# A change to a kernel

A Trainium2 kernel in raw Bass. Each change is traced through the code before it is run; then its result is given, and at the end why.

## The inputs

From the reference program:

~~~python
D_MODEL = 2048
BATCH = 1
SEQ = 256
DEPTH = 1
D_FF = 5504
SSD_D_INNER = 2048
SSD_HEAD_DIM = 64
SSD_HEADS = SSD_D_INNER // SSD_HEAD_DIM
SSD_GROUPS = 4
SSD_HEADS_PER_GROUP = SSD_HEADS // SSD_GROUPS
SSD_STATE = 128
SSD_CONV = 4
SSD_CHUNK = 128
SSD_CONV_DIM = SSD_D_INNER + 2 * SSD_GROUPS * SSD_STATE
S5_WIDTH = 1024
S5_GROUP_SIZE = 16
S5_GROUPS = S5_WIDTH // S5_GROUP_SIZE
S5_STATE = 64
OFF_XBC = SSD_D_INNER
OFF_DT = OFF_XBC + SSD_CONV_DIM
OFF_U = OFF_DT + SSD_HEADS
OFF_GATES = OFF_U + S5_WIDTH
IN_COLS = OFF_GATES + 2 * D_MODEL
N_ADA = 9
EPS = 1e-6
kernel_name = "hybrid_ssd_s5_gated_macaron_block"
~~~

The reference program's inputs, by name, type and shape:

~~~text
x: float32 [1, 256, 2048]
c: float32 [1, 2048]
w_ada: float32 [1, 2048, 18432]
b_ada: float32 [1, 18432]
norm_ffn1: float32 [1, 2048]
w_ffn1_in: float32 [1, 2048, 11008]
w_ffn1_out: float32 [1, 5504, 2048]
norm_mix: float32 [1, 2048]
w_in: float32 [1, 2048, 10272]
conv_w: float32 [1, 4, 3072]
conv_b: float32 [1, 3072]
dt_bias: float32 [1, 32]
a_log: float32 [1, 32]
d_ssd: float32 [1, 32]
ssd_norm_w: float32 [1, 2048]
w_a_proj: float32 [1, 2048, 2048]
s5_lambda_re: float32 [1, 64, 64]
s5_lambda_im: float32 [1, 64, 64]
s5_b_re: float32 [1, 64, 64, 16]
s5_b_im: float32 [1, 64, 64, 16]
s5_c_re: float32 [1, 64, 16, 64]
s5_c_im: float32 [1, 64, 16, 64]
s5_d: float32 [1, 64, 16]
s5_log_dt: float32 [1, 64]
w_b_glu: float32 [1, 1024, 4096]
w_out: float32 [1, 2048, 2048]
norm_ffn2: float32 [1, 2048]
w_ffn2_in: float32 [1, 2048, 11008]
w_ffn2_out: float32 [1, 5504, 2048]
norm_final: float32 [2048]
~~~

## The kernel

This version passes the check below. Parts that the changes do not touch are left out, as marked.

~~~python
from contextlib import ExitStack
import concourse.bass as bass
from concourse import mybir
F32 = mybir.dt.float32
F32R = mybir.dt.float32r
ACT = mybir.ActivationFunctionType
ALU = mybir.AluOpType
P = 128
D = 2048
S = 256
FF = 5504
NT = D // P
FT = FF // P
HEADS, HD, GROUPS, NST = 32, 64, 4, 128
# ... lines 15 to 21 left out
U = 1024
UT = U // P
S5G, S5I, S5P = 64, 16, 64
ST = S5G * S5P // P
OFF_GATES = OFF_U + U
EPS = 1e-6
# ... lines 28 to 33 stand in the diff
PI_C = TWO_PI - PI_A - PI_B
ROUND = 1.5 * 2.0 ** 23
# ... lines 36 to 46 stand in the diff
            self.chunks = [4, 4, 3, 3, 3, 3]
        elif k_tiles == 23:
            self.chunks = [4, 4, 4, 4, 4, 3]
        assert sum(self.chunks) == k_tiles
        self.slabs = n
        self.stream = [("w", 0, s) for s in range(n)]
        for s in range(n):
# ... lines 54 to 59 stand in the diff
def plan():
# ... lines 61 to 73 stand in the diff
            Phase("out", wout, 0, FT - FF1, 2, "resid", "ff", ada, gate=gate, row=FF1 * P, last=(n == 2),
# ... lines 75 to 81 stand in the diff
           ("gemm", Phase("z", "w_in", 0, NT, 2, "silu", "h", False, side="s5")),
           ("s5_end", None),
           ("gemm", Phase("gate_a", "w_in", OFF_GATES, NT, 2, "sig_a", "h", True, side="ssd")),
# ... lines 85 to 91 stand in the diff
class Run:
    def __init__(self):
        self.n = self.m = self.q = self.c = self.p = self.pt = 0
def build(nc, a):
    steps = plan()
    with ExitStack() as ctx:
# ... lines 98 to 100 left out
        def at(name, offset, shape, dt=F32):
            size = 4
            for s in shape[1:]:
                size *= s
            assert offset + size <= 53120 * 4, (name, offset + size)
            return nc.alloc_sbuf_tensor_at(name, shape, dt, offset=base + offset)
        def small(name, shape, dt=F32):
            size = 4
            for s in shape[1:]:
                size *= s
            size = (size + 31) // 32 * 32
            t = at(name, 200 * K + small_base[0], shape, dt)
            small_base[0] += size
            return t
        K = 1024
        xT = at("xT", 0, [P, NT, S])
        hs = at("hs", 16 * K, [P, NT, 2, S], F32R)
        raw = at("raw", 48 * K, [P, RING, 4, COLS])
        whi = at("whi", 80 * K, [P, SPLIT, 4, COLS], F32R)
        wlo = at("wlo", 96 * K, [P, SPLIT, 4, COLS], F32R)
        R = 112 * K
        W = R + 48 * K
        ffs = at("ffs", R, [P, FT - FF1, 2, S], F32R)
        xw = at("xw", R + 48 * K, [P, NT, S])
# ... lines 125 to 159 left out
        T = R + 80 * K
        sil = at("sil", T, [P, 2, S])
        prod = at("prod", T + 2 * K, [P, 2, S])
        half = at("half", W + 12 * K, [P, 2, COLS])
        gated = at("gated", T, [P, 2, COLS])
        sq = at("sq", T, [P, 4, S])
        acc = at("acc", T + 4 * K, [P, COLS])
        var = at("var", T + 6 * K, [P, S])
# ... lines 168 to 174 stand in the diff
        gm = small("gm", [P, 3, NT])
        hg = small("hg", [P, 3, NT])
        pv = small("pv", [P, 4, P])
        ident = small("ident", [P, P])
        ones = small("ones", [P, P])
        tri = small("tri", [P, P])
        cact = small("cact", [P, NT])
# ... lines 182 to 186 left out
        hb = small("hb", [P, 4, HEADS])
        ldt = small("ldt", [P, S5G])
# ... lines 189 to 192 left out
        ecs = small("ecs", [P, 2, HEADS])
        dta = small("dta", [P, 2, HEADS])
        dtb = small("dtb", [P, 2, HEADS])
# ... lines 196 to 201 stand in the diff
        gps = ctx.enter_context(nc.psum_tensor("gps", [P, 2, 4, S], F32))
        mps = ctx.enter_context(nc.psum_tensor("mps", [P, 4, 512], F32))
# ... lines 204 to 207 left out
        B_ADA = pv[:, 2:4, :].rearrange("p a b -> p (a b)")[:, 0:9 * NT]
        LAM_IM = pv[:, 3, 16:48]
        NORMS = [N_FFN1, N_MIX, N_FFN2]
        sems = {}
        def sem(name):
            if name not in sems:
                sems[name] = ctx.enter_context(nc.semaphore(name))
            return sems[name]
        def landed(slot):
            return sem(f"slab_landed{slot}")
        def psum_free(b):
            return sem(f"outputs_read{b}")
        raw_used, hi_ready, slab_done = sem("slab_used"), sem("hi_ready"), sem("slab_multiplied")
# ... lines 221 to 223 left out
        def mm(pe, out, lhsT, rhs, start, stop):
            return pe.matmul(out, lhsT, rhs, start=start, stop=stop, skip_group_check=True)
        @block.sync
        def _(sync):
# ... lines 228 to 267 stand in the diff
                    def body(i, narrow=False):
                        for pos, (what, g, s) in enumerate(ph.stream):
                            n = r.n + i * per + pos
# ... lines 271 to 294 left out
                elif kind == "final":
# ... lines 296 to 302 left out
                    sync.dma_start(out_t[:, 0, most:D], xout[:, 0, most:D]).then_inc(sem("out_written"), 16)
                    sync.wait_ge(sem("out_rest1"), 1)
                    sync.dma_start(out_t[:, 1, most:D], xout[:, 1, most:D]).then_inc(sem("out_written"), 16)
                    sync.wait_ge(sem("out_written"), 64)
        @block.gpsimd
        def _(pool):
            def mask(t, pattern, base, mult, op, fill):
                pool.affine_select(out=t, in_=t, compare_op=op, fill=fill, base=base, pattern=pattern,
                                   channel_multiplier=mult).then_inc(sem("mask_step"), 1)
# ... lines 312 to 317 stand in the diff
            pool.wait_ge(sem("mask_step"), 5)
            mask(ident[:, :], [[-1, P]], 0, 1, ALU.not_equal, 1.0)
            mask(tri[:, :], [[1, P]], 0, -1, ALU.is_ge, 0.0)
            mask(maskc[:, 0, :], [[-16, 8]], 0, 1, ALU.is_ge, 0.0)
            pool.wait_ge(sem("mask_step"), 8)
            mask(maskc[:, 0, :], [[16, 8]], 15, -1, ALU.is_ge, 0.0)
            pool.wait_ge(sem("mask_step"), 9)
            for half in range(2):
                pool.memset(maskc[64 * half:64 * half + 64, 1, :], 0.0).then_inc(sem("mask_step"), 1)
            for half in range(2):
                pool.memset(maskb[64 * half:64 * half + 64, half:half + 1], 1.0).then_inc(sem("mask_step"), 1)
            pool.wait_ge(sem("mask_step"), 13)
            pool.tensor_scalar(maskc[:, 1, :], maskc[:, 0, :], -1.0, None, ALU.mult).then_inc(sem("mask_step"), 1)
            pool.wait_ge(sem("mask_step"), 14)
            by_pair = maskc[:, :, :].rearrange("p r (j g) -> p r j g", g=2)
            pool.tensor_tensor(pairs[:, :, :], by_pair[:, :, 0, :], by_pair[:, :, 1, :], ALU.add
                               ).then_inc(sem("mask_step"), 1)
            pool.wait_ge(sem("mask_step"), 15)
            pool.tensor_tensor(pairs[:, :, :], pairs[:, :, :], by_pair[:, :, 2, :], ALU.add).then_inc(sem("mask_step"), 1)
            pool.wait_ge(sem("mask_step"), 16)
            pool.tensor_tensor(pairs[:, :, :], pairs[:, :, :], by_pair[:, :, 3, :], ALU.add).then_inc(sem("masks"), 1)
            def link(ins):
                ins.then_inc(sem("pool_step"), 1)
                chain[0] += 1
                pool.wait_ge(sem("pool_step"), chain[0])
# ... lines 343 to 350 left out
            pool.wait_ge(sem("h_lo"), NT)
# ... lines 352 to 360 left out
            pool.wait_ge(sem("heads_in"), 64)
# ... lines 362 to 428 left out
                pool.wait_ge(sem("ada_done"), 10 + n * 12 // 16)
# ... lines 430 to 446 left out
            pool.tensor_copy(tick[:, 0:1], ones[:, 0:1]).then_inc(sem("s5_constants"), 1)
            pool.wait_ge(sem("h_ready"), NT + 1)
            pool.dma_start(x_kept, xT[:, :, :].rearrange("p t s -> p (t s)")).then_inc(sem("x_saved"), 16)
            pool.wait_ge(sem("h_lo"), 2 * NT)
# ... lines 451 to 459 left out
            pool.wait_ge(sem("prod_free"), 1 + (FT + 3) // 4 + D // (COLS // 2))
            pool.dma_start(xT[:, :, :].rearrange("p t s -> p (t s)"), x_kept).then_inc(sem("x_back"), 16)
        @block.scalar
        def _(act):
            r = Run()
            def hi(lap, pos, m, mpos):
                act.wait_ge(landed(pos % RING), lap * 32 + 32)
                if not (isinstance(m, int) and m < SPLIT):
# ... lines 468 to 473 stand in the diff
            act.activation(cact[:, :], C_IN, ACT.Silu).then_inc(sem("c_act"), 1)
            for t in range(4):
# ... lines 476 to 482 stand in the diff
                m += 2 * ph.slabs * ph.bodies
            def first_slab(ph, s):
                n0, m0 = starts[id(ph)]
                hi(n0 // RING, s, m0 + s, s)
            def first_two(ph, i=None, side=iter(())):
                n0, m0 = starts[id(ph)]
                per = len(ph.stream)
                for s in range(2):
                    if i is None:
                        hi(n0 // RING, s, m0 + s, s)
                    else:
                        hi(n0 // RING + (i + 1) * (per // RING), s, m0 + (i + 1) * 2 * ph.slabs + s, s)
                    next(side, None)
# ... lines 496 to 499 left out
            def squares(ph, n, q):
                act.wait_ge(psum_free(n % 2), q)
                act.activation(sq[:, :, :], xT[:, 4 * n:4 * n + 4, :], ACT.Square, scale=D ** -0.5
                               ).then_inc(sem("squares"), 1)
# ... lines 504 to 511 left out
                                   ).then_inc(sem("squares"), 1)
# ... lines 513 to 517 left out
            def evacuate(ph, i, g, m_end, q):
# ... lines 519 to 540 left out
                elif ph.evac in ("copy", "silu", "sig_a", "sig_b"):
# ... lines 542 to 549 left out
                    dst, f = {"copy": (ub, ACT.Copy), "silu": (zb, ACT.Silu), "sig_a": (ga, ACT.Sigmoid),
                              "sig_b": (gb, ACT.Sigmoid)}[ph.evac]
                    act.activation(dst[:, bass.ds(8 * i + 4 * g, 4), :], out, f).then_inc(psum_free(b), 1)
# ... lines 553 to 561 stand in the diff
                def body(i, nxt):
# ... lines 563 to 598 left out
                body(ph.bodies - 1, following)
# ... lines 600 to 623 stand in the diff
                def copy_mats(k):
                    act.wait_ge(sem("s5_turned"), k + 1)
                    act.activation((mats[0] if k < 4 else mats_new)[:, k % 4].rearrange("p m c -> p (m c)"),
                                   mps[:, k % 2, :], ACT.Copy).then_inc(sem("s5_mats"), 1)
                act.wait_ge(sem("wdt_in"), 16)
                act.activation(wdth[:, :, :], wdt[:, :, :], ACT.Copy).then_inc(sem("wdt_hi"), 1)
# ... lines 630 to 633 left out
                act.activation(hb[:, 3, :], hb[:, 0, :], ACT.Exp).then_inc(sem("a_exp"), 1)
# ... lines 635 to 693 left out
            def split():
# ... lines 695 to 699 left out
                act.activation(hs[:, :, 0, :], xbc[:, 0:NT, :], ACT.Copy).then_inc(sem("y_hi"), 1)
                act.activation(ybs[:, :, 0, :], ub[:, :, :], ACT.Copy).then_inc(sem("y_hi"), 1)
            def final():
                most = 3 * D // 4
                act.wait_ge(sem("sum_squares"), 4)
                act.activation(rs_tok[:, :], mps[:, 2, 0:2], ACT.Sqrt, bias=eps[:, :]).then_inc(sem("deviation"), 1)
# ... lines 706 to 711 left out
            todo = list(weights)
# ... lines 713 to 724 stand in the diff
                    act.wait_ge(sem("s5_logdt"), 1)
                    act.activation(sp[:, 0, :], sp[:, 1, :], ACT.Exp).then_inc(sem("s5_dt"), 1)
                elif kind == "s5_sines":
# ... lines 728 to 730 left out
                    act.activation(sp[:, 7, :], sp[:, 3, :], ACT.Sin, scale=0.5).then_inc(sem("s5_sines"), 1)
# ... lines 732 to 742 left out
        def _(dve):
            r = Run()
            chain = [0]
            def link(ins):
                ins.then_inc(sem("vector_step"), 1)
                chain[0] += 1
                dve.wait_ge(sem("vector_step"), chain[0])
            def lo(lap, pos, m, mpos):
                for n, h in enumerate((slice(0, 2), slice(2, 4))):
                    dve.wait_ge(hi_ready, 2 * m + n + 1)
# ... lines 753 to 776 stand in the diff
                                  ).then_inc(sem("ada_done"), 1)
# ... lines 778 to 790 stand in the diff
                m += 2 * ph.slabs * ph.bodies
            def first_slab(ph, s):
                n0, m0 = starts[id(ph)]
                lo(n0 // RING, s, m0 + s, s)
            def first_two(ph, i=None, side=iter(()), between=None):
                n0, m0 = starts[id(ph)]
                per = len(ph.stream)
                for s in range(2):
                    if s == 1 and between is not None:
                        multiply(*between)
                    if i is None:
                        lo(n0 // RING, s, m0 + s, s)
                    else:
                        lo(n0 // RING + (i + 1) * (per // RING), s, m0 + (i + 1) * 2 * ph.slabs + s, s)
                    next(side, None)
# ... lines 806 to 812 left out
            def evacuate(ph, i, g, m_end, q):
# ... lines 814 to 823 left out
                elif ph.evac == "resid":
# ... lines 825 to 829 left out
                    gate = hg[:, ph.gate, :]
# ... lines 831 to 848 left out
                elif ph.evac == "conv":
                    dve.wait_ge(slab_done, m_end)
                    for op in range(4 * KW):
# ... lines 852 to 862 left out
                        ins.then_inc(sem("conv_step") if op < 15 else psum_free(b), 1)
                elif ph.evac == "mul_a":
                    dve.wait_ge(slab_done, m_end)
                    g_t = ga[:, bass.ds(8 * i + 4 * g, 4), :]
# ... lines 867 to 878 stand in the diff
                                      ).then_inc(sem("prod_free"), 1)
            def gemm(ph, following, side, after_norm):
                n0, m0 = starts[id(ph)]
                per, mper = len(ph.stream), 2 * ph.slabs
                for b in range(2):
                    if r.q:
                        dve.wait_ge(psum_free(b), r.q)
                if r.p:
                    dve.wait_ge(sem("prod_free"), r.p + 1)
                if ph.evac == "resid" and ph.gate is not None:
                    dve.wait_ge(sem("ada_done"), r.c)
                    if ph.gate == 1:
                        dve.wait_ge(sem("x_back"), 16)
                def body(i, nxt):
                    for g in range(2):
                        for pos, (what, gg, s) in enumerate(ph.stream):
                            lap = n0 // RING + i * (per // RING) + pos // RING
                            first = gg == 1 and s < 2
# ... lines 897 to 904 left out
                        if g == 1:
                            between = (ph, m0 + i * mper + 2 * ph.slabs, r.q + i + 1) if ph.evac == "pair" else None
# ... lines 907 to 928 left out
                r.c += ph.ada * ph.bodies
                r.p += {"pair": ph.bodies, "glu": 2 * ph.bodies}.get(ph.evac, 0)
# ... lines 931 to 949 stand in the diff
                def low(f):
                    dve.wait_ge(sem("h_hi"), NT * k + f + 1)
                    dve.scalar_tensor_tensor(out=hs[:, f, 1, :], in0=xw[:, f, :],
# ... lines 953 to 965 stand in the diff
                most = 3 * D // 4
                dve.wait_ge(sem("deviation"), 4)
                dve.reciprocal(rs_tok[:, :], rs_tok[:, :]).then_inc(sem("rs_tok"), 1)
# ... lines 969 to 1102 left out
            def s5():
# ... lines 1104 to 1107 left out
                for k in range(UT):
# ... lines 1109 to 1142 left out
                    dve.scalar_tensor_tensor(out=rs[:, :], in0=ub[:, k, :], scalar=S5_D[:, k:k + 1],
                                             in1=mps[:, 0, 0:S], op0=ALU.mult, op1=ALU.add).then_inc(sem("s5_y"), 1)
# ... lines 1145 to 1151 left out
                                  ).then_inc(sem("y_lo"), 1)
            todo = list(weights)
# ... lines 1154 to 1162 stand in the diff
                        dve.wait_ge(sem("ada_done"), r.c)
                        gates(ph.gate)
                    gemm(ph, todo[0] if todo else None, sides.get(ph.side, iter(())), after_norm)
                    after_norm = False
                elif kind == "s5_reciprocals":
# ... lines 1168 to 1171 left out
                    dve.reciprocal(sp[:, 13, :], sp[:, 13, :]).then_inc(sem("s5_recips"), 1)
# ... lines 1173 to 1181 left out
                    final()
        @block.tensor
# ... lines 1184 to 1193 stand in the diff
            for j in range(4):
                ins = pe.transpose(mps[:, 0, P * j:P * j + P], rows[:, j, :], ident[:, :])
            ins.then_inc(sem("rows_turned"), 1)
            pe.wait_ge(sem("x_in"), 16)
            for t in range(4):
                if t >= 2:
                    pe.wait_ge(sem("x_ready"), t - 1)
                for j in range(4):
                    for c in range(2):
                        f = 4 * t + j
                        ins = pe.transpose(gps[:, t % 2, j, P * c:P * c + P], xin[:, c, P * f:P * f + P], ident[:, :])
                ins.then_inc(sem("x_turned"), 1)
# ... lines 1206 to 1221 stand in the diff
                for j in range(4):
                    if n == 3:
                        pe.wait_ge(sem("squares"), squares_of(k, 4 + j))
                    if k < 3:
                        ins = mm(pe, mps[:, 2, 0:S], ones[:, :], sq[:, j, :], n + j == 0, n + j == 6)
                    else:
                        for c in range(2):
                            ins = mm(pe, mps[:, 2, c:c + 1], sq[:, j, P * c:P * c + P], ones[:, 0:1],
                                     n + j + c == 0, n + j == 6)
                if n == 3:
                    ins.then_inc(sem("sum_squares"), 1)
# ... lines 1233 to 1241 left out
            def gemm(ph, n0, m0, side, after_norm):
# ... lines 1243 to 1252 left out
                def slab_pair_by_tile(g, s, mp, k0):
                    for k in range(ph.chunks[s]):
                        pe.wait_ge(sem("h_lo"), NT * (norms[0] - 1) + k0 + k + 1)
                        for c in range(2):
                            tok = slice(P * c, P * c + P)
                            out = gps[:, g, 2 * c:2 * c + 2, :].rearrange("p h s -> p (h s)")
                            hi, lo = whi[:, mp % SPLIT, k, :], wlo[:, mp % SPLIT, k, :]
# ... lines 1260 to 1266 left out
                        pe.wait_ge(sem("h_lo"), NT * (norms[0] - 1) + k0 + k + 1)
# ... lines 1268 to 1324 left out
                                parts = (slab_pair_by_tile if ph.evac == "pair" else slab_plain_by_tile)(g, s, mp, k0)
# ... lines 1326 to 1360 left out
                owed[0] = 0
                if ph.evac == "pair":
# ... lines 1363 to 1377 stand in the diff
                        pe.wait_ge(sem("s5_blocks"), k + 1)
                        if k >= 2:
# ... lines 1380 to 1390 left out
                for c in range(2):
                    tok = slice(P * c, P * c + P)
# ... lines 1393 to 1434 left out
                        pe.wait_ge(sem("ada_done"), r.c)
# ... lines 1436 to 1453 left out
                        pe.wait_ge(sem("ada_done"), c_start + i)
# ... lines 1455 to 1483 left out
                    pe.wait_ge(sem("ada_done"), r.c)
# ... lines 1485 to 1513 left out
                            yield
                        s5_bu(k + 1)
# ... lines 1516 to 1526 stand in the diff
                elif kind == "gemm":
                    gemm(ph, n, m, sides.get(ph.side, iter(())), after_norm)
                    after_norm = False
# ... lines 1530 to 1557 left out
~~~

## The check

Each version is built for the chip and then run in the instruction-level simulator with its race detector on. The run must end, and the outputs must be finite and agree with the reference within bounds. A version can fail by a data race, a semaphore race, a deadlock, NaN or inf, wrong values, a read of memory that it has not written, or a refusal by the build. The simulator fills memory that was never written with NaN and refuses most reads of bytes that still belong to an earlier tile.

## Change 1, to the kernel above

~~~diff
--- before.py
+++ after.py
@@ -28,6 +28,8 @@
 COLS = 512
 RING = 4
 SPLIT = 2
+PRE = 7
+PRE_CHUNKS = (0, 4, 1, 5, 2, 6, 3, 7)
 FF1 = 20
 TWO_PI = 6.283185307179586
 PI_A, PI_B = 6.28125, 0.0019350051879882812
@@ -36,11 +38,11 @@
 PI_IN = 3.1415925
 class Phase:
     def __init__(self, name, weight, col, k_tiles, bodies, evac, moving, ada=False, pair=0, row=0,
-                 narrow=False, start=0, gate=None, last=False, side=False, q0=0, norm=None):
+                 narrow=False, start=0, gate=None, last=False, side=False, q0=0, norm=None, early=False):
         self.name, self.weight, self.col, self.bodies, self.evac = name, weight, col, bodies, evac
         self.moving, self.ada, self.pair, self.row, self.narrow = moving, ada, pair, row, narrow
         self.start, self.gate, self.last, self.side, self.q0 = start, gate, last, side, q0
-        self.norm = norm
+        self.norm, self.early = norm, early
         n = 6 if k_tiles > 16 else (k_tiles + 3) // 4
         self.chunks = [4] * n
         if k_tiles == 20:
@@ -54,6 +56,8 @@
             self.stream.append(("w", 1, s))
             if ada:
                 self.stream += [("ada", 0, t) for t in range(4) if t * min(n, 4) // 4 == s]
+        if early:
+            self.stream = [("w", g, s) for s in range(n) for g in range(2)]
         at = [k for k, (what, _, _) in enumerate(self.stream) if what == "ada"]
         self.back = [0] + [at[t] - at[t - 1] for t in range(1, 4)] if ada else []
         assert len(self.stream) % RING == 0 and n % SPLIT == 0
@@ -61,13 +65,14 @@
     def ffn(n, gate):
         win, wout = f"w_ffn{n}_in", f"w_ffn{n}_out"
         ada = n == 1
-        first = [Phase("in", win, 0, NT, 1, "pair", "h", True, pair=FF),
+        first = [Phase("in", win, 0, NT, 1, "pair", "h", False, pair=FF, early=True),
                  Phase("in", win, COLS, NT, FF1 // 4 - 1, "pair", "h", True, pair=FF, start=4)] if ada else [
-            Phase("in", win, 0, NT, 4, "pair", "h", True, pair=FF),
-            Phase("in", win, 4 * COLS, NT, FF1 // 4 - 4, "pair", "h", False, pair=FF, start=16)]
+            Phase("in", win, 0, NT, 3, "pair", "h", True, pair=FF),
+            Phase("in", win, 3 * COLS, NT, FF1 // 4 - 3, "pair", "h", False, pair=FF, start=12)]
         steps = [("gemm", first[0])]
+        steps += [("gemm", first[1])] + [("s5_step", None)] * ada
+        steps += [("gemm", Phase("out", wout, 0, FF1, 2, "resid", "ff", ada, gate=gate))]
         steps += [("s5_sines", None), ("s5_reciprocals", None)] * ada
-        steps += [("gemm", first[1]), ("gemm", Phase("out", wout, 0, FF1, 2, "resid", "ff", ada, gate=gate))]
         steps += [("gemm", p) for p in (
             Phase("in", win, FF1 * P, NT, (FT - FF1) // 4, "pair", "h", ada, pair=FF),
             Phase("in", win, (FT - 3) * P, NT, 1, "pair", "h", ada, pair=FF, start=FT - 3 - FF1, narrow=True),
@@ -75,7 +80,7 @@
                   norm=1 if n == 1 else 3))]
         return steps
     return (
-        [("prologue", None), ("norm", 0), ("s5_step", None)] + ffn(1, 0) + [("norm", 1)]
+        [("prologue", None)] + ffn(1, 0) + [("norm", 1)]
         + [("gemm", Phase("u", "w_in", OFF_U, NT, 1, "copy", "h", True, side="u")),
            ("u_end", None),
            ("gemm", Phase("xbc", "w_in", OFF_XBC, NT, 3, "conv", "h", False, side="s5")),
@@ -85,7 +90,8 @@
            ("gemm", Phase("gate_b", "w_in", OFF_GATES + D, NT, 2, "sig_b", "h", True, side="ssd", last=True)),
            ("split", None),
            ("gemm", Phase("a_proj", "w_a_proj", 0, NT, 2, "mul_a", "h", True)),
-           ("gemm", Phase("b_glu", "w_b_glu", 0, U // P, 4, "glu", "yb", False, pair=D)),
+           ("gemm", Phase("b_glu", "w_b_glu", 0, U // P, 2, "glu", "yb", False, pair=D)),
+           ("gemm", Phase("b_glu", "w_b_glu", 2 * COLS, U // P, 2, "glu", "yb", True, pair=D, q0=2)),
            ("gemm", Phase("w_out", "w_out", 0, NT, 2, "resid", "h", True, gate=1, norm=2)),
            ("norm", 2)] + ffn(2, 2) + [("final", None)]
     )
@@ -168,7 +174,9 @@
         rs = at("rs", T + 7 * K, [P, S])
         xin = at("xin", R, [P, 2, D])
         rows = at("rows", R + 16 * K, [P, 4, P])
-        ones_i = at("ones_i", R + 18 * K, [P, P])
+        pre = [at(f"pre{j}", o, [P, 4, COLS]) for j, o in enumerate(
+            (R + 20 * K, R + 28 * K, R + 36 * K, R + 64 * K, R + 72 * K, R, R + 8 * K))]
+        part = [at("part0", T, [P, COLS]), at("part1", T + 4 * K, [P, COLS])]
         xout = at("xout", 16 * K, [P, 2, D])
         xg = at("xg", R + 64 * K, [P, NT, S])
         mods = small("mods", [P, 9 * NT])
@@ -196,6 +204,7 @@
         tick = small("tick", [P, 8])
         rs_tok = small("rs_tok", [P, 2])
         eps = small("eps", [P, 1])
+        sel = small("sel", [P, 1])
         assert small_base[0] <= 53120 * 4 - 200 * K
         x_kept = nc.dram_tensor("x_kept", (P, NT * S), F32, kind="Internal").ap()
         rot_kept = nc.dram_tensor("rot_kept", (UT, P, 2, 4, S), F32, kind="Internal").ap()
@@ -228,40 +237,33 @@
             r = Run()
             x_t = a["x"][0].rearrange("(c p) d -> p c d", p=P)
             sync.dma_start(xin[:, :, :], x_t).then_inc(sem("x_in"), 16)
-            vec_list = [("c", a["c"][0], 0, 0), ("n1", a["norm_ffn1"][0], 16, 0), ("nm", a["norm_mix"][0], 32, 0),
-                        ("n2", a["norm_ffn2"][0], 48, 0), ("nf", a["norm_final"], 64, 0),
-                        ("sn", a["ssd_norm_w"][0], 80, 0), ("cb", a["conv_b"][0], 96, 0),
-                        ("sd", a["s5_d"][0].rearrange("g i -> (g i)"), 120, 0),
-                        ("cw", a["conv_w"][0].rearrange("k c -> (k c)"), 0, 1),
-                        ("lr", a["s5_lambda_re"][0].rearrange("g p -> (g p)"), 96, 1),
-                        ("b1", a["b_ada"][0][0:P * P], 0, 2), ("b2", a["b_ada"][0][P * P:], 0, 3),
-                        ("li", a["s5_lambda_im"][0].rearrange("g p -> (g p)"), 16, 3),
-                        ("pad", a["b_ada"][0][0:80 * P], 48, 3)]
-            for _, v, row, tile in vec_list:
-                v = v.rearrange("(t p) -> t p", p=P)
-                sync.dma_start(rows[row:row + v.shape[0], tile, :], v).then_inc(sem("rows_in"), 16)
-            for j, name in enumerate(("a_log", "dt_bias", "d_ssd")):
-                sync.dma_start(hb[:, j, :], a[name][0:1, :].broadcast_to([P, HEADS])).then_inc(sem("heads_in"), 16)
-            sync.dma_start(ldt[:, :], a["s5_log_dt"][0:1, :].broadcast_to([P, S5G])).then_inc(sem("heads_in"), 16)
-            def slab(n, pos, src_parts, by_tensor=None):
-                if by_tensor is not None:
-                    sync.wait_ge(sem("ada_products"), by_tensor)
-                elif not (isinstance(n, int) and n < RING):
+            def slab(n, pos, src_parts):
+                if not (isinstance(n, int) and n < RING):
                     sync.wait_ge(raw_used, n - (RING - 1))
                 for dst, src in src_parts:
                     sync.dma_start(dst, src).then_inc(landed(pos % RING), 32 // len(src_parts))
             ada = a["w_ada"][0].rearrange("(k p) n -> p k n", p=P)
-            def ada_slab(n, pos, c, s, by_tensor=None):
-                slab(n, pos, [(raw[:, pos % RING, :, :], ada[:, 4 * s:4 * s + 4, bass.ds(c * COLS, COLS)])], by_tensor)
+            def ada_slab(n, pos, c, s):
+                slab(n, pos, [(raw[:, pos % RING, :, :], ada[:, 4 * s:4 * s + 4, bass.ds(c * COLS, COLS)])])
             for kind, ph in steps:
                 if kind == "prologue":
-                    for s in range(4):
-                        ada_slab(s, s, 0, s)
-                    with sync.Fori(1, 8) as i:
-                        for s in range(4):
-                            ada_slab(i * 4 + s, s, i, s, i if s == 0 else None)
-                    sync.wait_ge(sem("ada_products"), 8)
-                    r.n, r.c = 32, 8
+                    w_in = a["w_ffn1_in"][0].rearrange("(k p) n -> p k n", p=P)
+                    for q, c in enumerate(PRE_CHUNKS):
+                        for t in range(4):
+                            n = 4 * q + t
+                            if n >= PRE:
+                                sync.wait_ge(sem("pre_used"), n - (PRE - 1))
+                            elif n >= PRE - 2:
+                                sync.wait_ge(sem("x_turned"), 4)
+                            sync.dma_start(pre[n % PRE][:, :, :], ada[:, 4 * t:4 * t + 4, c * COLS:(c + 1) * COLS]
+                                           ).then_inc(sem(f"pre_landed{n % PRE}"), 16)
+                        for s in {2: (0,), 4: (1,), 6: (2, 3)}.get(q, ()):
+                            for g in range(2):
+                                slab(2 * s + g, 2 * s + g, [(raw[:, (2 * s + g) % RING, :, :],
+                                                             w_in[:, 4 * s:4 * s + 4, g * FF:g * FF + COLS])])
+                    r.c = 8
+                elif kind == "gemm" and ph.early:
+                    r.n += len(ph.stream)
                 elif kind == "gemm":
                     w = a[ph.weight][0][ph.row:ph.row + sum(ph.chunks) * P, :].rearrange("(k p) n -> p k n", p=P)
                     per = len(ph.stream)
@@ -312,6 +314,11 @@
             pool.memset(ident[:, :], 0.0).then_inc(sem("mask_step"), 1)
             pool.memset(ones[:, :], 1.0).then_inc(sem("mask_step"), 1)
             pool.memset(eps[:, :], EPS).then_inc(sem("eps_set"), 1)
+            pool.memset(sel[:, :], 0.0).then_inc(sem("sel_set"), 1)
+            pool.wait_ge(sem("sel_set"), 1)
+            for j in range(4):
+                pool.memset(sel[32 * j:32 * j + 1, :], 1.0).then_inc(sem("sel_set"), 1)
+            pool.wait_ge(sem("sel_set"), 5)
             pool.memset(tri[:, :], 1.0).then_inc(sem("mask_step"), 1)
             pool.memset(maskb[:, :], 0.0).then_inc(sem("mask_step"), 1)
             pool.memset(maskc[:, :, :], 1.0).then_inc(sem("mask_step"), 1)
@@ -468,6 +475,21 @@
                     act.wait_ge(slab_done, m - (SPLIT - 1))
                 for h in (slice(0, 2), slice(2, 4)):
                     act.activation(whi[:, mpos % SPLIT, h, :], raw[:, pos % RING, h, :], ACT.Copy).then_inc(hi_ready, 1)
+            vec_list = [("c", a["c"][0], 0, 0), ("n1", a["norm_ffn1"][0], 16, 0), ("nm", a["norm_mix"][0], 32, 0),
+                        ("n2", a["norm_ffn2"][0], 48, 0), ("nf", a["norm_final"], 64, 0),
+                        ("sn", a["ssd_norm_w"][0], 80, 0), ("cb", a["conv_b"][0], 96, 0),
+                        ("sd", a["s5_d"][0].rearrange("g i -> (g i)"), 120, 0),
+                        ("cw", a["conv_w"][0].rearrange("k c -> (k c)"), 0, 1),
+                        ("lr", a["s5_lambda_re"][0].rearrange("g p -> (g p)"), 96, 1),
+                        ("b1", a["b_ada"][0][0:P * P], 0, 2), ("b2", a["b_ada"][0][P * P:], 0, 3),
+                        ("li", a["s5_lambda_im"][0].rearrange("g p -> (g p)"), 16, 3),
+                        ("pad", a["b_ada"][0][0:80 * P], 48, 3)]
+            for _, v, row, tile in vec_list:
+                v = v.rearrange("(t p) -> t p", p=P)
+                act.dma_start(rows[row:row + v.shape[0], tile, :], v).then_inc(sem("rows_in"), 16)
+            for j, name in enumerate(("a_log", "dt_bias", "d_ssd")):
+                act.dma_start(hb[:, j, :], a[name][0:1, :].broadcast_to([P, HEADS])).then_inc(sem("heads_in"), 16)
+            act.dma_start(ldt[:, :], a["s5_log_dt"][0:1, :].broadcast_to([P, S5G])).then_inc(sem("heads_in"), 16)
             act.wait_ge(sem("rows_turned"), 1)
             act.activation(pv[:, :, :].rearrange("p a b -> p (a b)"), mps[:, 0, :], ACT.Copy).then_inc(sem("vectors"), 1)
             act.wait_ge(sem("vectors"), 1)
@@ -476,7 +498,7 @@
                 act.wait_ge(sem("x_turned"), t + 1)
                 act.activation(xT[:, 4 * t:4 * t + 4, :], gps[:, t % 2, :, :], ACT.Copy).then_inc(sem("x_ready"), 1)
             weights = [ph for kind, ph in steps if kind == "gemm"]
-            starts, n, m = {}, 32, 0
+            starts, n, m = {}, 0, 0
             for ph in weights:
                 starts[id(ph)] = (n, m)
                 n += len(ph.stream) * ph.bodies
@@ -553,9 +575,14 @@
                 elif ph.evac == "glu":
                     act.wait_ge(sem("prod_free"), r.p + i * 2 + g + 1)
                     act.activation(sil[:, :, :], out[:, 2:4, :], ACT.Sigmoid).then_inc(sem("silu_ready"), 1)
-                    act.wait_ge(sem("merged"), i * 2 + g + 1)
-                    act.activation(hs[:, bass.ds(4 * i + 2 * g, 2), 0, :], prod[:, :, :], ACT.Copy
+                    act.wait_ge(sem("merged"), (ph.q0 + i) * 2 + g + 1)
+                    act.activation(hs[:, bass.ds(4 * (ph.q0 + i) + 2 * g, 2), 0, :], prod[:, :, :], ACT.Copy
                                    ).then_inc(sem("ff_hi"), 1)
+            def early(ph, following):
+                evacuate(ph, 0, 0, 7, 1)
+                first_two(following)
+                evacuate(ph, 0, 1, 8, 1)
+                r.q = r.p = r.pt = 1
             def gemm(ph, following, side, after_norm):
                 n0, m0 = starts[id(ph)]
                 per, mper = len(ph.stream), 2 * ph.slabs
@@ -600,24 +627,40 @@
                 r.q += ph.bodies
                 r.p += {"pair": ph.bodies, "glu": 2 * ph.bodies}.get(ph.evac, 0)
                 r.pt += ph.bodies * (ph.evac == "pair")
+            def tile_hi(k, f):
+                act.wait_ge(sem("h_ready"), NT * k + f + 1)
+                act.activation(hs[:, f, 0, :], xw[:, f, :], ACT.Identity,
+                               bias=mods[:, 48 * k + f:48 * k + f + 1]).then_inc(sem("h_hi"), 1)
+            def prologue():
+                def chunk(q):
+                    act.wait_ge(sem("pre_used"), 4 * q + 4)
+                    if q >= 2:
+                        act.wait_ge(sem("ada_sum"), q - 1)
+                    act.activation(part[q % 2][:, :], mps[:, q % 2, :], ACT.Copy).then_inc(sem("ada_rows"), 1)
+                act.wait_ge(sem("x_ready"), 4)
+                for t in range(4):
+                    act.activation(xw[:, 4 * t:4 * t + 4, :], xT[:, 4 * t:4 * t + 4, :], ACT.Square,
+                                   scale=D ** -0.5).then_inc(sem("squares"), 1)
+                chunk(0)
+                act.wait_ge(sem("eps_set"), 1)
+                act.wait_ge(sem("sum_squares"), 1)
+                act.activation(rs[:, :], mps[:, 2, 0:S], ACT.Sqrt, bias=eps[:, :]).then_inc(sem("deviation"), 1)
+                for p in range(4):
+                    if p:
+                        chunk(2 * p)
+                        for n in ((4, 5, 6, 7) if p == 3 else (2 * p - 2, 2 * p - 1)):
+                            hi(n // RING, n, n, n)
+                    chunk(2 * p + 1)
+                    for f in range(4 * p, 4 * p + 4):
+                        tile_hi(0, f)
             def norm(k, following):
-                if k == 0:
-                    act.wait_ge(sem("x_ready"), 4)
-                    for t in range(4):
-                        act.activation(xw[:, 4 * t:4 * t + 4, :], xT[:, 4 * t:4 * t + 4, :], ACT.Square,
-                                       scale=D ** -0.5).then_inc(sem("squares"), 1)
-                    first_slab(following, 0)
-                    act.wait_ge(sem("eps_set"), 1)
-                else:
-                    act.wait_ge(slab_done, r.m)
+                act.wait_ge(slab_done, r.m)
                 act.wait_ge(sem("sum_squares"), k + 1)
                 act.activation(rs[:, :], mps[:, 2, 0:S], ACT.Sqrt, bias=eps[:, :]).then_inc(sem("deviation"), 1)
                 first_slab(following, 1)
                 for t in range(4):
                     for f in range(4 * t, 4 * t + 4):
-                        act.wait_ge(sem("h_ready"), NT * k + f + 1)
-                        act.activation(hs[:, f, 0, :], xw[:, f, :], ACT.Identity,
-                                       bias=mods[:, 48 * k + f:48 * k + f + 1]).then_inc(sem("h_hi"), 1)
+                        tile_hi(k, f)
                     if t in (1, 2):
                         first_slab(following, t + 1)
             def u_side():
@@ -713,12 +756,17 @@
             sides = {"u": u_side(), "s5": s5(), "ssd": ssd()}
             after_norm = False
             for kind, ph in steps:
-                if kind == "norm":
+                if kind == "prologue":
+                    prologue()
+                elif kind == "norm":
                     norm(ph, todo[0])
                     after_norm = True
                 elif kind == "gemm":
                     todo.pop(0)
-                    gemm(ph, todo[0] if todo else None, sides.get(ph.side, iter(())), after_norm)
+                    if ph.early:
+                        early(ph, todo[0])
+                    else:
+                        gemm(ph, todo[0] if todo else None, sides.get(ph.side, iter(())), after_norm)
                     after_norm = False
                     r.m += 2 * ph.slabs * ph.bodies
                 elif kind == "s5_step":
@@ -753,24 +801,24 @@
                     ins = dve.tensor_tensor(wlo[:, mpos % SPLIT, h, :], raw[:, pos % RING, h, :],
                                             whi[:, mpos % SPLIT, h, :].bitcast(F32), ALU.subtract)
                 ins.then_inc(raw_used, 1)
-            def ada_slab(lap, pos, c, s, back, first=0):
+            def ada_slab(lap, pos, c, s, back):
                 dve.wait_ge(landed(pos % RING), lap * 32 + 32)
                 for k in range(4):
                     kk = 4 * s + k
                     w = raw[:, pos % RING, k, :]
-                    if kk == first:
+                    if kk == 0:
                         ins = dve.tensor_scalar(acc[:, :], w, cact[:, kk:kk + 1], None, ALU.mult)
                     else:
                         if k:
-                            dve.wait_ge(sem("ada_step"), c * 12 + 3 * s + k)
+                            dve.wait_ge(sem("ada_step"), (c - 8) * 12 + 3 * s + k)
                         else:
                             dve.wait_ge(raw_used, lap * RING + pos % RING + 1 - back)
                         ins = dve.scalar_tensor_tensor(out=acc[:, :], in0=w, scalar=cact[:, kk:kk + 1], in1=acc[:, :],
                                                        op0=ALU.mult, op1=ALU.add)
                     if k < 3:
-                        ins.then_inc(sem("ada_step"), 4 if first and kk == first else 1)
+                        ins.then_inc(sem("ada_step"), 1)
                     else:
-                        ins.then_inc(raw_used, 2 if first and s == 1 else 1)
+                        ins.then_inc(raw_used, 1)
             def ada_end(c):
                 dve.wait_ge(sem("ada_sum"), c + 1)
                 dve.tensor_tensor(mods[:, bass.ds(4 * c, 4)], mps[:, 3, 0:4], B_ADA[:, bass.ds(4 * c, 4)], ALU.add
@@ -778,13 +826,9 @@
             dve.wait_ge(sem("masks"), 1)
             dve.wait_ge(sem("c_act"), 1)
             dve.memset(prod[:, :, :], 0.0).then_inc(sem("prod_free"), 1)
-            with dve.Fori(0, 8) as i:
-                for s in range(1, 4):
-                    ada_slab(i, s, i, s, 1, first=4)
-                ada_end(i)
             r.c = 8
             weights = [ph for kind, ph in steps if kind == "gemm"]
-            starts, n, m = {}, 32, 0
+            starts, n, m = {}, 0, 0
             for ph in weights:
                 starts[id(ph)] = (n, m)
                 n += len(ph.stream) * ph.bodies
@@ -867,12 +911,12 @@
                     dve.tensor_tensor(g_t, out, g_t, ALU.mult).then_inc(psum_free(b), 1)
                 elif ph.evac == "glu":
                     p = r.p + i * 2 + g
-                    t = bass.ds(4 * i + 2 * g, 2)
-                    dve.wait_ge(sem("silu_ready"), i * 2 + g + 1)
+                    t = bass.ds(4 * (ph.q0 + i) + 2 * g, 2)
+                    dve.wait_ge(sem("silu_ready"), (ph.q0 + i) * 2 + g + 1)
                     dve.tensor_tensor(prod[:, :, :], sil[:, :, :], out[:, 0:2, :], ALU.mult).then_inc(psum_free(b), 1)
                     dve.wait_ge(psum_free(b), q)
                     dve.tensor_tensor(prod[:, :, :], prod[:, :, :], gb[:, t, :], ALU.mult).then_inc(sem("p_b"), 1)
-                    dve.wait_ge(sem("p_b"), i * 2 + g + 1)
+                    dve.wait_ge(sem("p_b"), (ph.q0 + i) * 2 + g + 1)
                     dve.tensor_tensor(prod[:, :, :], prod[:, :, :], ga[:, t, :], ALU.add).then_inc(sem("merged"), 1)
                     dve.wait_ge(sem("ff_hi"), p + 1)
                     dve.tensor_tensor(hs[:, t, 1, :], prod[:, :, :], hs[:, t, 0, :].bitcast(F32), ALU.subtract
@@ -931,19 +975,7 @@
             def gates(k):
                 link(dve.tensor_scalar(hg[:, k, :], mods[:, 16 * (3 * k + 2):16 * (3 * k + 3)],
                                        1.0 if k == 1 else 0.5, None, ALU.mult))
-            def norm(k, following):
-                dve.wait_ge(sem("ada_done"), r.c)
-                for b in range(2):
-                    if r.q:
-                        dve.wait_ge(psum_free(b), r.q)
-                link(dve.tensor_scalar(gm[:, k, :], mods[:, 16 * (3 * k + 1):16 * (3 * k + 2)], 1.0, None, ALU.add))
-                link(dve.tensor_tensor(gm[:, k, :], gm[:, k, :], NORMS[k], ALU.mult))
-                if k == 0:
-                    first_slab(following, 0)
-                elif k == 1:
-                    dve.wait_ge(sem("s5_constants"), 1)
-                dve.wait_ge(sem("deviation"), k + 1)
-                link(dve.reciprocal(rs[:, :], rs[:, :]))
+            def tiles(k, t):
                 def scaled(f):
                     dve.scalar_tensor_tensor(out=xw[:, f, :], in0=xT[:, f, :], scalar=gm[:, k, f:f + 1],
                                              in1=rs[:, :], op0=ALU.mult, op1=ALU.mult).then_inc(sem("h_ready"), 1)
@@ -953,13 +985,48 @@
                                              scalar=mods[:, 48 * k + f:48 * k + f + 1],
                                              in1=hs[:, f, 0, :].bitcast(F32), op0=ALU.add, op1=ALU.subtract
                                              ).then_inc(sem("h_lo"), 1)
+                for f in range(4 * t, 4 * t + 4):
+                    scaled(f)
+                    if f % 4 >= 2:
+                        low(f - 2)
+                low(4 * t + 2)
+                low(4 * t + 3)
+            def prologue():
+                def chunk(q):
+                    c = PRE_CHUNKS[q]
+                    dve.wait_ge(sem("ada_sum"), q + 1)
+                    dve.tensor_tensor(mods[:, 4 * c:4 * c + 4], mps[:, 3, 0:4], B_ADA[:, 4 * c:4 * c + 4], ALU.add
+                                      ).then_inc(sem("ada_done"), 1)
+                chunk(0)
+                dve.wait_ge(sem("deviation"), 1)
+                link(dve.reciprocal(rs[:, :], rs[:, :]))
+                for p in range(4):
+                    if p:
+                        chunk(2 * p)
+                        for n in ((4, 5, 6, 7) if p == 3 else (2 * p - 2, 2 * p - 1)):
+                            lo(n // RING, n, n, n)
+                    chunk(2 * p + 1)
+                    dve.wait_ge(sem("ada_done"), 2 * p + 2)
+                    four = slice(4 * p, 4 * p + 4)
+                    link(dve.tensor_scalar(gm[:, 0, four], mods[:, NT + 4 * p:NT + 4 * p + 4], 1.0, None, ALU.add))
+                    link(dve.tensor_tensor(gm[:, 0, four], gm[:, 0, four], NORMS[0][:, four], ALU.mult))
+                    tiles(0, p)
+            def early(ph, following):
+                first_two(following, between=(ph, 8, 1))
+                evacuate(ph, 0, 1, 8, 1)
+                r.q = r.p = 1
+            def norm(k, following):
+                dve.wait_ge(sem("ada_done"), r.c)
+                for b in range(2):
+                    dve.wait_ge(psum_free(b), r.q)
+                link(dve.tensor_scalar(gm[:, k, :], mods[:, 16 * (3 * k + 1):16 * (3 * k + 2)], 1.0, None, ALU.add))
+                link(dve.tensor_tensor(gm[:, k, :], gm[:, k, :], NORMS[k], ALU.mult))
+                if k == 1:
+                    dve.wait_ge(sem("s5_constants"), 1)
+                dve.wait_ge(sem("deviation"), k + 1)
+                link(dve.reciprocal(rs[:, :], rs[:, :]))
                 for t in range(4):
-                    for f in range(4 * t, 4 * t + 4):
-                        scaled(f)
-                        if f % 4 >= 2:
-                            low(f - 2)
-                    low(4 * t + 2)
-                    low(4 * t + 3)
+                    tiles(k, t)
                     if t < 3:
                         first_slab(following, t + 1)
             def final():
@@ -1154,9 +1221,14 @@
             sides = {"u": u_side(), "s5": s5(), "ssd": ssd()}
             after_norm = False
             for kind, ph in steps:
-                if kind == "norm":
+                if kind == "prologue":
+                    prologue()
+                elif kind == "norm":
                     norm(ph, todo[0])
                     after_norm = True
+                elif kind == "gemm" and ph.early:
+                    todo.pop(0)
+                    early(ph, todo[0])
                 elif kind == "gemm":
                     todo.pop(0)
                     if ph.evac == "resid" and ph.row == 0:
@@ -1184,10 +1256,10 @@
         def _(pe):
             r = Run()
             owed, ff_from = [0], [0]
-            def ada_end(c, used, fresh=True):
+            def ada_end(c, used):
                 pe.wait_ge(raw_used, used)
                 for j in range(4):
-                    ins = mm(pe, mps[:, 3, j:j + 1], acc[:, P * j:P * j + P], ones[:, 0:1], fresh and j == 0, True)
+                    ins = mm(pe, mps[:, 3, j:j + 1], acc[:, P * j:P * j + P], ones[:, 0:1], j == 0, True)
                 ins.then_inc(sem("ada_sum"), 1)
             pe.wait_ge(sem("masks"), 1)
             pe.wait_ge(sem("rows_in"), 14 * 16)
@@ -1206,16 +1278,55 @@
             pe.wait_ge(sem("x_ready"), 4)
             pe.wait_ge(sem("vectors"), 1)
             pe.wait_ge(sem("c_act"), 1)
-            with pe.Fori(0, 8) as i:
-                pe.wait_ge(sem("ada_done"), i)
-                pe.wait_ge(landed(0), i * 32 + 32)
-                for k in range(4):
+            pe.wait_ge(sem("sel_set"), 5)
+            def prologue():
+                def products(q):
+                    if q >= 2:
+                        pe.wait_ge(sem("ada_rows"), q - 1)
+                    for t in range(4):
+                        n = 4 * q + t
+                        pe.wait_ge(sem(f"pre_landed{n % PRE}"), 16 * (n // PRE) + 16)
+                        for j in range(4):
+                            ins = mm(pe, mps[32 * j:32 * j + 32, q % 2, :],
+                                     cact[:, 4 * t + j:4 * t + j + 1].broadcast_to([P, 32]),
+                                     pre[n % PRE][:, j, :], t == 0, t == 3)
+                        ins.then_inc(sem("pre_used"), 1)
+                def total(q):
+                    pe.wait_ge(sem("ada_rows"), q + 1)
+                    if q:
+                        pe.wait_ge(sem("ada_done"), q)
                     for j in range(4):
-                        ins = mm(pe, mps[:, 3, j:j + 1], raw[:, 0, k, P * j:P * j + P], cact[:, k:k + 1],
-                                 k + j == 0, False)
-                ins.then_inc(sem("ada_products"), 1)
-                ada_end(i, i * RING + RING, fresh=False)
-            r.c = 8
+                        ins = mm(pe, mps[:, 3, j:j + 1], part[q % 2][:, P * j:P * j + P], sel[:, :], j == 0, True)
+                    ins.then_inc(sem("ada_sum"), 1)
+                def early_slabs(s):
+                    for g in range(2):
+                        n = 2 * s + g
+                        pe.wait_ge(raw_used, n + 1)
+                        for k in range(4 * s, 4 * s + 4):
+                            pe.wait_ge(sem("h_lo"), k + 1)
+                            for c in range(2):
+                                tok = slice(P * c, P * c + P)
+                                out = gps[:, g, 2 * c:2 * c + 2, :].rearrange("p h s -> p (h s)")
+                                hi, lo = whi[:, n % SPLIT, k % 4, :], wlo[:, n % SPLIT, k % 4, :]
+                                mm(pe, out, hs[:, k, 0, tok], hi, k == 0, False)
+                                mm(pe, out, hs[:, k, 0, tok], lo, False, False)
+                                ins = mm(pe, out, hs[:, k, 1, tok], hi, False, k == NT - 1)
+                        ins.then_inc(slab_done, 1)
+                products(0)
+                for t in range(4):
+                    pe.wait_ge(sem("squares"), t + 1)
+                    for j in range(4):
+                        f = 4 * t + j
+                        ins = mm(pe, mps[:, 2, 0:S], ones[:, :], xw[:, f, :], f == 0, f == NT - 1)
+                ins.then_inc(sem("sum_squares"), 1)
+                total(0)
+                for q in range(1, 8):
+                    products(q)
+                    total(q)
+                    if q in (2, 4, 6):
+                        early_slabs(q // 2 - 1)
+                early_slabs(3)
+                r.c = 8
             def sum_group(k, n):
                 if n < 3:
                     pe.wait_ge(sem("squares"), squares_of(k, n + 1))
@@ -1363,15 +1474,7 @@
                     owed[0] = 3 if ph.narrow else 4
                 r.p += {"pair": ph.bodies, "glu": 2 * ph.bodies}.get(ph.evac, 0)
             def norm(k):
-                if k:
-                    sum_group(k, 3)
-                    return
-                for t in range(4):
-                    pe.wait_ge(sem("squares"), t + 1)
-                    for j in range(4):
-                        f = 4 * t + j
-                        ins = mm(pe, mps[:, 2, 0:S], ones[:, :], xw[:, f, :], f == 0, f == NT - 1)
-                ins.then_inc(sem("sum_squares"), 1)
+                sum_group(k, 3)
             def u_side():
                 def turns(k):
                     for k in (k, k + 1):
@@ -1516,11 +1619,17 @@
             def final():
                 sum_group(3, 3)
                 turn_out(3)
-            n, m = 32, 0
+            n, m = 0, 0
             sides = {"u": u_side(), "s5": s5(), "ssd": ssd()}
             norms, after_norm = [0], False
             for kind, ph in steps:
-                if kind == "norm":
+                if kind == "prologue":
+                    prologue()
+                    norms[0] += 1
+                elif kind == "gemm" and ph.early:
+                    ff_from[0], owed[0], r.q, r.p = 0, 4, 1, 1
+                    n, m = n + len(ph.stream), m + 2 * ph.slabs
+                elif kind == "norm":
                     norm(ph)
                     norms[0] += 1
                     after_norm = True
~~~

### Trace

1. Hunks in order.
   - Constants: `PRE`, `PRE_CHUNKS`. `Phase` gains `early`, with a stream of 8 interleaved by g.
   - `plan`: norm 0 joins the prologue. Ada chunks move off the first FFN body and one ffn2 body onto two bodies of a split `b_glu`. `s5_step` and `s5_sines` come later.
   - Buffers: seven 8 KiB `pre` slots, `part0`/`part1`, `sel`. `ones_i` goes.
   - Sync: vector loads leave; `pre` loads and eight early slabs (n = 0..7) arrive, with `pre_landed*`, `pre_used`, `landed`.
   - Pool: five memsets on `sel_set`.
   - Act: vector DMAs, `prologue`, `early`, q0 in glu; n starts at 0.
   - DVE: `ada_step` rebased to c-8; `tiles`, `prologue`, `early`.
   - PE: `products` (banks 0/1), `total` (bank 3), `early_slabs` (gps).

2. Ada totals. 2048·9/512 = 36 chunks. New count: 8 prologue, then ffn1 4+2+5+1+2 = 14 (22), u 1 (23), gate_a 2 (25), gate_b 2 (27), a_proj 2 (29), b_glu 2 (31), w_out 2 (33), ffn2 3 (36). Gate 0 needs chunks 8..11: 8+4 = 12 at the first resid. Norm 1 needs 12..19 and has 22; norm 2 needs 24..31 and has 33; gate 2 needs 32..35 and has 36. Each consumer's `dve.wait_ge(sem("ada_done"), r.c)` carries the same total. Pool's `10 + n * 12 // 16` gives 21 at n = 15, under 22; its loop range is left out.

3. Do the `pre` slots overlap live bytes? `xin` is R..R+16K, `rows` R+16K..18K, `xw` R+48K..64K. The slots are R+20K..44K, R+64K..80K and R..16K. Only slots 5 and 6 overlap `xin`, and n = 5, 6 wait `x_turned` 4, the end of all transposes. `part0` is T..T+2K, `prod` T+2K..4K, `part1` T+4K..6K (on `acc`), `rs` T+7K: disjoint while live. Allocations in the omitted lines cannot be compared.

4. Slot reuse. n = 7 waits `pre_used` 1 (n = 0 consumed); n = 31 waits 25 (n = 24 consumed, same slot 3). PE waits `16 * (n // PRE) + 16`: n = 7 waits 32 on slot 0. One DMA is in flight per slot semaphore, so the Trainium skill's warning about two DMAs filling one count does not bite.

5. Are the product matmuls legal and right? Output `mps[32*j:32*j+32, q % 2, :]` is 512 fp32, one bank, start partitions 0/32/64/96. The Trainium skill allows column tiles at those starts. `start` is t == 0 per j; the clear covers one bank × the written quadrant, so the four open groups do not disturb each other. All 32 rows of each quadrant hold the same sum; `sel` is 1 at partitions 0, 32, 64, 96 and 0 elsewhere, so `part^T @ sel` adds the four k residues once each. `act.activation(part...)` fills all 128 partitions first. PE waits `sel_set` 5, reachable only after all five memsets.

6. Bank handoff. Bank 0 earlier holds the turned rows; `pe.wait_ge(sem("vectors"), 1)` precedes `products(0)`. `products(q)` waits `ada_rows` q-1, so chunk q-2 was copied out. `chunk(q)` waits `ada_sum` q-1, so `part` of q-2 was read. `total(q)` waits `ada_done` q before rewriting bank 3. Within `total`, only j == 0 starts; later columns find clear bits and overwrite.

7. Is there a cycle? PE order is P0, squares, T0, P1, T1, P2, T2, early 0, P3, T3, P4, T4, early 1, P5, T5, P6, T6, early 2, P7, T7, early 3. Early 0 needs `raw_used` 1, 2 and `h_lo` 4. Act runs chunk 2, then hi 0, 1; DVE runs chunk 2, then lo 0, 1; tiles 0 came after chunk 1. Sync loads slabs 0, 1 after the q = 2 loads, whose last, n = 11, needs `pre_used` 5 from P1. Chunk 3 on act follows hi 1 and needs only P3. No cycle there.

8. Middle and last trips. hi m = 2 waits `slab_done` 1, from early 0. Sync slabs n = 4..7 wait `raw_used` 1..4; lo 2, 3 come in DVE p = 2 before that. Early 2 needs lo 4, 5, which follow chunk 6 (T6 precedes early 2). hi 6 and 7 wait `slab_done` 5 and 6, made by early 2 before P7. Chunk 7 then needs P7. Tiles 3 follow chunk 7, and early 3 waits `h_lo` 13..16. Everything drains.

9. Norm 0 values. q = 2p yields chunk p (shift, mods 4p..), q = 2p+1 yields chunk 4+p (scale, mods 16+4p..). DVE waits `ada_done` 2p+2 before `gm`. Act reads the shift only after `h_ready`, which is behind that wait. `xw` is overwritten only after `deviation`, after PE's `sum_squares`. `NORMS[0]` comes from `pv`, ordered by `c_act`.

10. Handing over. Early slabs accumulate with `k == 0` starting each full bank, two banks per g. g = 0 ends at slab n = 6, so `evacuate(ph, 0, 0, 7, 1)` waits the right count; g = 1 uses 8. Does `half` (W+12K, inside `xw` tiles 12..15) get written while DVE still reads `xw`? `slab_done` 7 lies behind PE's wait on `h_lo` 16, so no. Following phase: n0 = 8, lap 2, m0 = 8; sync's `r.n` is 8, and n = 8 waits `raw_used` 5. r.q and r.p of 1 match one pair body. The left-out DVE body may treat g = 0 separately; `early` passes `between=(ph, 8, 1)`, matching the printed formula for g == 1.

11. `b_glu` with ada: k_tiles 8, two slabs, stream w00 w01 w10 a0 a1 w11 a2 a3, length 8, divisible by 4; back = [0, 1, 2, 1]. `raw_used` p+1-back names the prior ada slab exactly. `ada_step` (c-8)·12 starts at 0 now that the prologue adds none. `sil` and `prod` end at T+4K, below `acc`. `silu_ready`, `merged`, `p_b` use q0+i: the second phase starts at 5, after four. `r.p` advances by 4 per phase, matching `prod_free`.

12. Moved loads and steps. `rows_in` still totals 14·16 and `heads_in` 64. `s5_step` and the sines still precede norm 1's `s5_constants` wait; no printed FFN line needs their result. `sel` adds 32 bytes to the small area; its total cannot be formed from the printed lines.

13. Weighing. No printed line yields a fault. The riskiest new access is the `pre` slots 5 and 6 over `xin`, closed by `sync.wait_ge(sem("x_turned"), 4)`; next is the early-slab interleave, which step 8 drains. Remaining risk is in omitted allocations and omitted pool or gemm lines. The forecast is a pass.

Verdict before the run: it passes the check (chance of passing: 77 in 100).

### Result

The version passed the check. It also gave the right result on a Trainium2 chip.

## Why change 1 passed

A near version failed with a data race:

~~~text
RaceCondition: Serialization hazard (Pool instruction with Q7 core 0 writing SBUF partitions 32-47 then Pool instruction with Q7 core 2 writing SBUF partitions 32-47): the earlier instruction is Pool instruction #10 and engine Pool is only synchronized with Pool instructions through #8 when the current instruction issues; two Q7 cores both reading, or both writing, the same 16 SBUF partitions at the same time can corrupt data and hang the Pool engine (seen on trn2 hardware). Make the Pool engine wait for the earlier instruction's completion before it issues the current one.
Earlier instruction:
[cut]
~~~

From that version to this one:

~~~diff
--- before.py
+++ after.py
@@ -319,4 +319,5 @@
             for j in range(4):
                 pool.memset(sel[32 * j:32 * j + 1, :], 1.0).then_inc(sem("sel_set"), 1)
+            pool.wait_ge(sem("sel_set"), 5)
             pool.memset(tri[:, :], 1.0).then_inc(sem("mask_step"), 1)
             pool.memset(maskb[:, :], 0.0).then_inc(sem("mask_step"), 1)
~~~

The place where it could most easily have broken is the new group of Pool memsets. `pool.memset(sel[32 * j:32 * j + 1, :], 1.0)` starts at partitions 0, 32, 64 and 96. Since the Q7 cores are counted from the operand's start partition, core 0 does all four. The next instruction, `pool.memset(tri[:, :], 1.0)`, starts at partition 0 and gives partitions 32-47 to core 2. Those are the same 16 partitions that core 0 writes when j is 1, although the tensors differ.

The rule comes from the message: two cores both writing the same 16 partitions can corrupt data and hang Pool, so Pool must wait for the earlier completion. The Trainium skill's GPSIMD page likewise says that consecutive Pool instructions are no barrier between cores. `pool.wait_ge(sem("sel_set"), 5)` before the `tri` memset supplies that wait: one zeroing memset and four row memsets make 5.

The near version lacks only that line. Its message names core 0 then core 2 on partitions 32-47, with Pool synchronized through #8, which fits the wait for 1 after the zeroing memset. The pair is likely the j = 1 memset (#10) and the `tri` memset; the message is cut before naming them.

The trace in hindsight. The pass does not rest on a step that closed the riskiest place. Step 1 lists "five memsets on `sel_set`" and step 5 confirms only that the reader of `sel` sees all five; no step asks which Q7 core serves each memset or quotes Pool's own wait for 5. Step 13 puts the risk at the `pre` slots over `xin` instead. Steps 7 and 8, on a cycle and the last trips, are borne out by a run that ended. The result also settles step 12's open total for the small area, step 3's uncompared allocations and step 10's doubt about the left-out DVE body, for this build and these inputs. Steps 2, 3, 10 and 12 leaned in part on left-out lines and said so.

To carry over. When a Pool instruction on an operand starting at a partition other than 0 is added, work out which Q7 core serves each 16 partitions there and in its Pool neighbours.
